# A change to a kernel

A Trainium2 kernel in raw Bass. Each change is traced through the code before it is run; then its result is given, and at the end why.

## The inputs

From the reference program:

~~~python
D_MODEL = 1024
BATCH = 1
SEQ = 1024
DEPTH = 1
HEAD_DIM = 64
D_ATTN = D_MODEL // 2
D_RWKV = D_MODEL - D_ATTN
N_Q_HEADS = D_ATTN // HEAD_DIM
N_KV_HEADS = max(1, N_Q_HEADS // 4)
Q_PER_KV = N_Q_HEADS // N_KV_HEADS
D_KV = N_KV_HEADS * HEAD_DIM
WINDOW = 128
BLOCK = 128
N_BUCKETS = 32
MAX_DISTANCE = 128
N_RWKV_HEADS = D_RWKV // HEAD_DIM
LORA_DECAY = 64
LORA_ICLR = 64
LORA_GATE = 128
RWKV_COLS = 3 * D_RWKV + LORA_DECAY + LORA_ICLR + LORA_GATE
RWKV_SPLITS = (D_RWKV, 2 * D_RWKV, 3 * D_RWKV, 3 * D_RWKV + LORA_DECAY, 3 * D_RWKV + LORA_DECAY + LORA_ICLR)
D_IN = D_ATTN + 2 * D_KV + RWKV_COLS
D_FF = 4 * D_MODEL
CONV_WIDTH = 3
NORM_EPS = 1e-6
GN_EPS = 64e-5
NEG_INF = -1e30
CHUNK = 64
D_MIX = D_MODEL
GLA_W = D_MIX // 2
GLA_HEADS = 4
GLA_DV = GLA_W // GLA_HEADS
GLA_DK = GLA_DV // 2
GLA_QK_W = GLA_HEADS * GLA_DK
GLA_GATE_RANK = 16
GLA_GATE_TAU = 16.0
HGRN_W = D_MIX // 4
HGRN_HEADS = 4
HGRN_DV = HGRN_W // HGRN_HEADS
HGRN_DK = 64
SB_HEADS = 4
def setup_inputs(seed=0):
    out = dict(first_inputs(seed))
    for name, value in second_inputs(seed + 1).items():
        if name != "x":
            out[name + "_2"] = value
    return out
def setup_inputs(seed=0):
    import zlib
    import numpy as np
    out = dict(_drawn_inputs(seed))
    spreads = {}
    factors = {'norm_mix_post': 3.331,
     'norm_ffn_pre': 3.561,
     'norm_ffn_post': 43.399,
     'sinks': 26.303,
     'ln_x_g': 3.662,
     'ln_x_b': 3.699,
     'conv_b': 3.426,
     'b_ada_2': 5.946,
     'w_gla_gate2_2': 3.281,
     'b_gla_gate_2': 8.0,
     'gla_norm_w_2': 72.068,
     'hgrn_norm_w_2': 96.241}
    for name, (base, spread) in spreads.items():
        noise = np.random.default_rng([zlib.crc32(name.encode()), seed]).standard_normal(out[name].shape)
        drawn = base * np.exp(spread * noise) if base else spread * noise
        out[name] = __import__('jax').numpy.asarray(drawn.astype(out[name].dtype))
    for name, factor in factors.items():
        out[name] = (out[name] * factor).astype(out[name].dtype)
    return out
~~~

## The kernel

This version passes the check below. Parts that the changes do not touch are left out, as marked.

~~~python
from contextlib import ExitStack, contextmanager
import numpy as np
import concourse.bass as bass
from concourse import mybir
ACT = mybir.ActivationFunctionType
ALU = mybir.AluOpType
F32 = mybir.dt.float32
F32R = mybir.dt.float32r
U32 = mybir.dt.uint32
AX_X = mybir.AxisListType.X
P = 128
T = 1024
D = 1024
KT = D // P
NB = T // P
RC = 64
# ... lines 17 to 20 left out
SCALE = 64 ** -0.5
N_BUCKETS, MAX_DISTANCE = 32, 128
G_IN, G_OUT, G_FFN = 0, 20, 28
FFN_GROUPS, GROUP = 4, 8
G_IN2 = G_FFN + FFN_GROUPS * 3 * GROUP
N_GATE2, N_CHAN2, N_TOK2 = 8, 13, 8
G_OUT2 = G_IN2 + N_GATE2 + N_CHAN2 + N_TOK2
# ... lines 28 to 43 left out
        self.eng, self.busy = eng, False
# ... lines 45 to 49 left out
    def wait_ge(self, sem, value):
        self.settle()
        self.eng.wait_ge(sem, value)
# ... lines 53 to 64 left out
def build(nc, dr, stop=99):
    with ExitStack() as ctx:
        sems = {}
        def S(name):
            if name not in sems:
                sems[name] = ctx.enter_context(nc.semaphore(name))
            return sems[name]
        def at(name, shape, unit, dt=F32, off=0):
            return nc.alloc_sbuf_tensor_at(name, shape, dt, offset=BASE + int(unit * UNIT) + off)
# ... lines 74 to 76 left out
        x_hi = at("x_hi", [P, KT, T], 6, F32R)
# ... lines 78 to 83 left out
        def par(name, a=0, n=None, p0=0, p1=P):
            c, w = COL[name]
            return cst[p0:p1, c + a:c + a + (w - a if n is None else n)]
# ... lines 87 to 99 left out
        proj = at("proj", [P, 20, T], 22)
# ... lines 101 to 105 left out
        bias = at("bias", [P, 8, 256], 47)
# ... lines 107 to 138 left out
        o1 = proj[:, 6:10, :]
        rk2 = at("rk2", [P, 4, T], 18)
        oc = at("oc", [P, 2, T], 42)
# ... lines 142 to 147 left out
        gv = at("gv", [P, T], 48)
        x2 = at("x2", [P, KT, T], 22)
        proj2 = at("proj2", [P, N_CHAN2, T], 22)
# ... lines 151 to 156 stand in the diff
        g5 = at("g5", [P, 2, T], 14)
        lbt = at("lbt", [P, 2, T], 16)
        pl = Places((10, 22), (43, 49))
        e7 = pl("e7", [P, 2, 7, 4, P])
        s_m = pl("s_m", [P, 2, 8, P])
        zz = pl("zz", [P, 2, 4, P])
# ... lines 163 to 168 left out
        gmask = pl("gmask", [P, 8, P])
# ... lines 170 to 179 left out
        hn_r = at("hn_r", [P, 96], 45, off=512)
        gate_in = at("gate_in", [P, 2, T], 46)
        y2 = at("y2", [P, KT, T], 22)
        x3 = at("x3", [P, KT, T], 30)
        ps = ctx.enter_context(nc.psum_tensor("ps", [P, 8, 512], F32))
        def pair(b):
            return ps[:, b:b + 2, :].rearrange("p a b -> p (a b)")
        def rs_of(n):
            return pair(4 + 2 * (n % 2))
        sm = {}
        for name, w in (("eps", 1), ("silu_c", 8), ("ada", 24), ("omka", 4), ("kn", 64), ("kinv", 64),
                        ("mx", 8), ("nm", 8), ("es", 8), ("den", 8), ("rec", 8), ("lb_d", 2), ("lb_e", 2), ("lb", 2), ("omlb", 2), ("ecl", 8), ("one", 1), ("took", 1), ("took_v", 1)):
# ... lines 192 to 197 left out
        gate_dram = nc.dram_tensor("gate_spill", (8, P, T), F32).ap()
        sq_of = {0: sq_a, 1: sq_a, 2: sq_a, 3: sq_b, 4: sq_b, 5: sq_a}
        pairs_a, pairs_b, pairs_c = (at(f"pairs_{u}", [P, 2, T], u) for u in (30, 38, 34))
# ... lines 201 to 206 stand in the diff
        @block.sync
        def _(sp):
            def load(g, u):
# ... lines 210 to 212 left out
            with sp.Fori(1, N_TILES // 2) as i:
                for u in range(2):
                    g = sp.snap(2 * i + u)
                    src = dr["wall"][bass.ds(g, 1)]
                    sp.wait_ge(S("w_split"), 2 * i + u - 1)
                    load(src, u).then_inc(S(f"w_in{u}"), 16)
# ... lines 219 to 222 left out
        def _(pool):
            def split(g, u, turn, first=False):
# ... lines 225 to 227 left out
                nc.gpsimd.tensor_tensor(w_hi[:, u, :, :], w_raw[:, u, :, :],
                                        sm["one"].unsqueeze(2).to_broadcast([P, KT, P]), ALU.mult).then_inc(S("w_hi_done"), 1)
                pool.wait_ge(S("w_hi_done"), g + 1)
                nc.gpsimd.tensor_tensor(w_lo[:, u, :, :], w_raw[:, u, :, :], w_hi[:, u, :, :].bitcast(F32),
                                        ALU.subtract).then_inc(S("w_split"), 1)
# ... lines 233 to 242 left out
            def exponents(b, s, first=False):
# ... lines 244 to 249 left out
                for l in range(7):
# ... lines 251 to 253 left out
                    tt(e[:, :, 0:hw], ref, c_[:, :, 0:hw], ALU.subtract).then_inc(S("d_done"), 1)
                    tt(e[:, :, hw:], c_[:, :, hw:], ref, ALU.subtract).then_inc(S("d_done"), 1)
# ... lines 256 to 268 left out
        def _(pe):
# ... lines 270 to 387 left out
            def spread(src, m, b0):
                for t in range(NB):
                    for h in range(2):
                        c = (m * NB + t) * 2 + h
                        last = mm(ps[64 * h:64 * h + 64, b0 + t // 4, (t % 4) * P:(t % 4 + 1) * P],
                                  src[:, c:c + 1].to_broadcast([P, 64]), par("ident"), start=True, stop=True)
                return last
# ... lines 395 to 406 left out
            with pe.Fori(0, 8) as i:
# ... lines 408 to 444 left out
                for s in range(2):
# ... lines 446 to 465 left out
                    for m, q in H2:
                        o = ps[q, 7, m * 64:m * 64 + 64]
                        mm(o, st[q, s, m, :], ar[q, s, m, 1, :], start=True, stop=False)
                        mm(o, u_sb[q, m, :], m1[q, s, m, 64:], start=False, stop=False)
# ... lines 470 to 482 stand in the diff
                              par("mean_half"), start=True, stop=True)
                last.then_inc(S("gn_mm"), 1)
            pe.wait_ge(S("gn_rstd"), 1)
            pe.wait_ge(S("oc_done"), 4)
# ... lines 487 to 498 stand in the diff
            gemm(G_OUT, 0, x_hi, x_lo, parts=("x_lo_done", 8))
            gemm(G_OUT + 1, 1, x_hi, x_lo)
            with pe.Fori(G_OUT // 2 + 1, G_FFN // 2) as i:
                for u in range(2):
                    gemm(2 * i + u, u, x_hi, x_lo)
            norm_sum(1)
            norm_sum(2)
            with pe.Fori(0, FFN_GROUPS) as gr:
                with pe.Fori(0, GROUP) as j:
                    g = pe.snap(G_FFN + 3 * GROUP * gr + 2 * j)
                    for u in range(2):
                        gemm(g + u, u, x_hi, x_lo, parts=None if u else ("x_lo_done", 16))
# ... lines 511 to 518 left out
            gemm(G_IN2, 0, x_hi, x_lo, parts=("x_lo_done", 24))
            gemm(G_IN2 + 1, 1, x_hi, x_lo)
            with pe.Fori(G_IN2 // 2 + 1, (G_IN2 + N_GATE2 + N_CHAN2 - 1) // 2) as i:
                for u in range(2):
                    gemm(2 * i + u, u, x_hi, x_lo)
# ... lines 524 to 529 stand in the diff
                    pe.wait_ge(S("turn_cp"), n)
# ... lines 531 to 536 stand in the diff
            with pe.Fori(1, N_TOK2 // 2 - 1) as i:
                for u in range(2):
                    gemm(2 * i + (g0 + 1 + u), (g0 + 1 + u) % 2, x_hi, x_lo)
                    turn2(2 * i + u, u)
# ... lines 541 to 552 stand in the diff
            def gla_block(b, s, last=False):
                if not last:
                    pe.wait_ge(S("kh_done"), b + 1)
                    pe.wait_ge(S("khT_cp"), b + 1)
                    for m in range(4):
                        i_ = nc.tensor.transpose(ps[:, 6, m * P:(m + 1) * P], kh[:, m, :], par("ident"))
                    i_.then_inc(S("khT_mm"), 1)
                for l in range(8):
                    if l < 7:
                        pe.wait_ge(S("z_done"), 7 * b + l + 1)
                    pe.wait_ge(S("lev_cp"), 8 * b + l + 1)
# ... lines 564 to 575 stand in the diff
                        pe.wait_ge(S("st2_upd"), b + 1)
                        for h in range(4):
                            q = slice(64 * (h % 2), 64 * (h % 2) + 64)
                            mm(ps[q, 7, (h // 2) * P:(h // 2 + 1) * P], kh[:, h // 2, q], v_b[:, s, h, :],
                               start=True, stop=True)
                            i_ = mm(ps[q, 7, 256 + (h // 2) * 64:256 + (h // 2) * 64 + 64], kh[:, 2 + h // 2, q],
                                    v_b[:, s, 4 + h // 2, q], start=True, stop=True)
                        i_.then_inc(S("ds2_mm"), 1)
# ... lines 584 to 591 left out
                for h in range(4):
# ... lines 593 to 595 left out
                    i_ = mm(o, st2[q, 256 + (h // 2) * 64:256 + (h // 2) * 64 + 64], qe[q, s, 2 + h // 2, :],
                            start=False, stop=True)
                i_.then_inc(S("o2_mm"), 1)
# ... lines 599 to 646 left out
            for k in range(6):
                pe.wait_ge(S("hn_sq"), k + 1)
                for t in range(NB):
                    last = mm(ps[:, 0, (k * NB + t) * 2:(k * NB + t) * 2 + 2], sq_h[:, k % 2, t * P:(t + 1) * P],
                              par("mean2") if k < 4 else par("mean_half"), start=True, stop=True)
                last.then_inc(S("hn_mm"), 1)
            pe.wait_ge(S("hn_rstd"), 1)
            for k in range(6):
                if k >= 2:
                    pe.wait_ge(S("hn_out"), k - 1)
                spread(hn_r, k, 2 + 2 * (k % 2)).then_inc(S("hn_bc"), 1)
            if stop <= 5:
                return
            g0 = G_OUT2
            gemm(g0, g0 % 2, x_hi, x_lo, parts=("x_lo_done", 32))
            gemm(g0 + 1, (g0 + 1) % 2, x_hi, x_lo)
            with pe.Fori(1, 4) as i:
                for u in range(2):
                    gemm(2 * i + (g0 + u), (g0 + u) % 2, x_hi, x_lo)
            norm_sum(5)
        @block.scalar
        def _(eng):
            act = InOrder(eng)
            fn = act.op(nc.scalar.activation)
            def copy(out, in_):
                return fn(out, in_, ACT.Copy)
# ... lines 673 to 675 left out
            def norm(n, src, ready):
                for k in range(KT):
# ... lines 678 to 680 left out
                    fn(sq_of[n][:, k % 2, :], src(k), ACT.Square).then_inc(S("norm_sq"), 1)
                act.wait_ge(S("norm_mm"), 4 * n + 4)
                fn(rs_of(n), rs_of(n), ACT.Sqrt, bias=sm["eps"]).then_inc(S("norm_root"), 1)
            def high(n, src, sem):
                for k in range(KT):
                    if sem:
                        act.wait_ge(S(sem), 8 * n + k + 1)
                    copy(x_hi[:, k, :], src(k)).then_inc(S("x_hi_done"), 1)
# ... lines 689 to 699 left out
            fn(sm["silu_c"], par("c"), ACT.Silu).then_inc(S("c_silu"), 1)
            norm(0, lambda k: x_in[:, k, :], lambda k: act.wait_ge(S(f"x_in{k // 4}"), 16))
            act.wait_ge(S("bias_mm"), 1)
            copy(bias_row[0:8, :], ps[0:8, 0, 0:384]).then_inc(S("bias_cp"), 1)
            act.wait_ge(S("bias_cp"), 1)
            act.dma_start(bias_dram, bias_row[0:8, :].unsqueeze(1).to_broadcast([8, P, 384])).then_inc(S("bias_out"), 16)
# ... lines 706 to 711 left out
            for g in range(6):
# ... lines 713 to 715 left out
                copy(proj[:, g, :] if g < 5 else raw[:, 1, :], pair(2 * (g % 2))).then_inc(S("gemm_evac"), 1)
            act.wait_ge(S("turn_mm"), 1)
            copy(proj[:, 5, :], pair(4)).then_inc(S("turn_cp"), 1)
            for g in (6, 7):
                act.wait_ge(S("gemm_mm"), g + 1)
                copy(raw[:, g % 2, :], pair(2 * (g % 2))).then_inc(S("gemm_evac"), 1)
# ... lines 722 to 774 left out
            def key_squares(m):
# ... lines 776 to 778 left out
                fn(tt_[:, m % 2, :], kkn[:, m, :], ACT.Square).then_inc(S("kn_sq"), 1)
            def rates(m):
# ... lines 781 to 784 left out
                fn(kka[:, m, :], pair(2), ACT.Sigmoid, bias=par("a0", m, 1)).then_inc(S("lora_sig"), 1)
# ... lines 786 to 788 left out
            fn(proj[:, 19, :], proj[:, 19, :], ACT.Sigmoid).then_inc(S("lora_act"), 1)
# ... lines 790 to 793 left out
            fn(sm["kn"], ps[:, 4, 0:64], ACT.Sqrt).then_inc(S("kn_sqrt"), 1)
# ... lines 795 to 802 left out
            def prepare(c, s):
# ... lines 804 to 806 left out
                copy(v_ch[:, s, :, :], proj[:, 14:18, t]).then_inc(S("ch_exp"), 1)
            def chunk_pair(i, last=False):
# ... lines 809 to 812 left out
                for l in range(5):
                    for s in range(2):
                        act.wait_ge(S(f"y_mm{s}"), 5 * i + l + 1)
                        copy(y_sb[:, s, :, :], ps[:, 4 * s, 0:256]).then_inc(S(f"y_cp{s}"), 1)
                for s in range(2):
                    c = 2 * i + s
                    act.wait_ge(S("rhs_mm"), c + 1)
                    copy(rhs[:, :, :], ps[:, 6, 0:256]).then_inc(S("rhs_cp"), 1)
# ... lines 821 to 824 left out
                    copy(o1[:, :, bass.ds(c * RC, RC)], ps[:, 7, 0:256].rearrange("p (m t) -> p m t", t=RC))\
# ... lines 826 to 831 left out
                prepare(s, s)
            with act.Fori(0, 7) as i:
                chunk_pair(i)
# ... lines 835 to 840 stand in the diff
                    act.wait_ge(S("gn_mm"), m - 1)
                fn(osq[:, m % 2, :], pair(2 * (m % 2)), ACT.Square).then_inc(S("gn_sq"), 1)
            act.wait_ge(S("gn_var"), 1)
# ... lines 844 to 851 stand in the diff
            def y1_tile(k):
                g = G_OUT + k
                act.wait_ge(S("gemm_mm"), g + 1)
                copy(y1[:, k, :], pair(2 * (g % 2))).then_inc(S("gemm_evac"), 1)
# ... lines 856 to 860 left out
            eng.preload_act_table_set("gelu_apprx_tanh_and_others")
            with act.Fori(0, FFN_GROUPS) as gr:
                with act.Fori(0, GROUP) as j:
                    p = act.snap(GROUP * gr + j)
                    g = act.snap(G_FFN + 3 * GROUP * gr + 2 * j)
                    for u, dst in enumerate((cg, cv)):
# ... lines 867 to 869 left out
                        fn(dst[:, :], pair(2 * u), ACT.Identity, bias=par("conv_b")[:, bass.ds(col, 1)],
                           scale=par("conv_w")[:, bass.ds(128 + col, 1)]).then_inc(S("conv_a"), 1)
                    act.wait_ge(S("gemm_evac"), g + 1)
                    fn(cg[:, :], cg[:, :], ACT.Gelu_apprx_tanh).then_inc(S("gelu"), 1)
                    act.wait_ge(S("prod"), p + 2)
                    copy(f_hi[:, bass.ds(j, 1), :], gv[:, :].unsqueeze(1)).then_inc(S("f_hi_done"), 1)
            act.wait_ge(S("gemm_mm"), G_IN2)
            act.dma_start(x2[:, :, :], x1_dram.rearrange("p (k t) -> p k t", t=T)).then_inc(S("x1_back"), 16)
            act.wait_ge(S("gemm_evac"), G_IN2)
# ... lines 879 to 885 left out
            for k in range(N_GATE2):
                g = G_IN2 + k
                if k >= 2:
                    act.wait_ge(S(f"gate_out{k % 2}"), 16 * (k // 2))
                act.wait_ge(S("gemm_mm"), g + 1)
                fn(gate_st[:, k % 2, :], pair(2 * (g % 2)), ACT.Silu).then_inc(S("gemm_evac"), 1)
                act.wait_ge(S("gemm_evac"), g + 1)
                act.dma_start(gate_dram[k], gate_st[:, k % 2, :]).then_inc(S(f"gate_out{k % 2}"), 16)
            for k in range(N_CHAN2):
                g = G_IN2 + N_GATE2 + k
                act.wait_ge(S("gemm_mm"), g + 1)
                if k in (0, 1, 9, 10):
                    i_ = fn(proj2[:, k, :], pair(2 * (g % 2)), ACT.Copy, scale=SCALE)
# ... lines 899 to 904 stand in the diff
            for k in range(N_TOK2):
                g = G_IN2 + N_GATE2 + N_CHAN2 + k
                act.wait_ge(S("gemm_mm"), g + 1)
# ... lines 908 to 939 stand in the diff
            act.sem_inc(S("o2_cp"), 1)
            act.wait_ge(S("kb_done"), 2)
            def stage(b, s):
                t = bass.ds(b * P, P)
                copy(c_b[:, s, :, :], c4[:, :, t])
                copy(k_b[:, s, :, :], proj2[:, 4:8, t])
                copy(q_b[:, s, :, :], proj2[:, 0:4, t])
                copy(v_b[:, s, :, :], v2[:, 0:6, :, :].rearrange("p j t c -> p j (t c)")[:, :, t]).then_inc(S("blk_stage"), 1)
            def exponentials(b, s, early=False):
                act.wait_ge(S("d_done"), 15 * b + 1)
                fn(e_end[:, :, :], e_end[:, :, :], ACT.Exp)
                fn(qe[:, s, :, :], c_b[:, s, :, :], ACT.Exp).then_inc(S("e_done"), 1)
                for l in range(7):
                    act.wait_ge(S("d_done"), 15 * b + 2 * l + 3)
                    fn(e7[:, s, l, :, :], e7[:, s, l, :, :], ACT.Exp).then_inc(S("e_done"), 1)
                if not early:
                    act.wait_ge(S("st2_upd"), b)
                fn(sm["ecl"][:, 4 * s:4 * s + 4].unsqueeze(2), c_b[:, s, :, P - 1:P], ACT.Exp).then_inc(S("ecl_done"), 1)
            def gla_block(b, s, first=False, last=False):
                if not last:
                    stage(b + 1, 1 - s)
                    act.wait_ge(S("khT_mm"), b + 1)
                    copy(kh[:, :, :], ps[:, 6, :].rearrange("p (m c) -> p m c", c=P)).then_inc(S("khT_cp"), 1)
# ... lines 963 to 965 left out
                for h in range(2):
# ... lines 967 to 969 left out
                    i_ = copy(proj2[q, 4:6, t], ps[q, 4 + h, 256:].rearrange("p (m t) -> p m t", t=P))
                i_.then_inc(S("o2_cp"), 1)
# ... lines 972 to 983 left out
            def soft(n):
# ... lines 985 to 992 left out
                fn(a, a, ACT.Ln, bias=1.0).then_inc(S("sb_ln"), 1)
            def take_out(h):
                act.wait_ge(S("sb_pv"), NB * (h + 1))
                q = slice(64 * (h % 2), 64 * (h % 2) + 64)
                copy(proj2[q, 9 + h // 2, :], pair(4 + 2 * (h // 2))[q, :]).then_inc(S("oc2_cp"), 1)
            soft(0)
            soft(1)
            for n, (h, b) in enumerate(steps):
# ... lines 1001 to 1003 left out
                fn(wts[:, n % 2, b * P:], pair(2 * (n % 2))[:, b * P:], ACT.Exp).then_inc(S("sb_w"), 1)
# ... lines 1005 to 1009 left out
            for k in range(6):
# ... lines 1011 to 1013 left out
                    act.wait_ge(S("o2_cp"), 9)
                fn(sq_h[:, k % 2, :], proj2[:, k, :], ACT.Square).then_inc(S("hn_sq"), 1)
# ... lines 1016 to 1028 stand in the diff
            act.dma_start(x3[:, :, :], x2_dram.rearrange("p (k t) -> p k t", t=T)).then_inc(S("x2_back"), 16)
            def y2_tile(k):
                g = G_OUT2 + k
                act.wait_ge(S("gemm_mm"), g + 1)
                copy(y2[:, k, :], pair(2 * (g % 2))).then_inc(S("gemm_evac"), 1)
# ... lines 1034 to 1040 left out
        def _(eng):
            dve = InOrder(eng)
            tt, ts, stt = (dve.op(f) for f in (nc.vector.tensor_tensor, nc.vector.tensor_scalar,
                                               nc.vector.scalar_tensor_tensor))
            vcopy, memset, reciprocal, scan, reduce_max, copy_pred = (dve.op(f) for f in (
# ... lines 1046 to 1050 left out
            def norm_pair(n, j):
# ... lines 1052 to 1054 left out
                tt(pairs_of[n][:, j % 2, :], sq_of[n][:, 0, :], sq_of[n][:, 1, :], ALU.add).then_inc(S("norm_pair"), 1)
# ... lines 1056 to 1058 left out
            def low(n, k, src):
                dve.wait_ge(S("x_hi_done"), 8 * n + k + 1)
                tt(x_lo[:, k, :], src, x_hi[:, k, :].bitcast(F32), ALU.subtract).then_inc(S("x_lo_done"), 1)
            def apply(n, k, buf, src, gain, shift=None):
                i_ = stt(buf[:, k % 2, :], src(k), gain(k), rs_of(n), ALU.mult, ALU.mult)
                if shift is not None:
                    i_ = ts(buf[:, k % 2, :], buf[:, k % 2, :], shift(k), None, ALU.add)
                i_.then_inc(S("h_done"), 1)
# ... lines 1067 to 1073 left out
            def modulation(n):
# ... lines 1075 to 1077 left out
                if k == 0:
                    i_ = ts(acc, w, sm["silu_c"][:, 0:1], None, ALU.mult)
                else:
                    i_ = stt(acc, w, sm["silu_c"][:, k:k + 1], acc, ALU.mult, ALU.add)
                i_.then_inc(S("ada_acc"), 1)
# ... lines 1083 to 1090 left out
            ts(sm["ada"][:, 8:16], sm["ada"][:, 8:16], 1.0, None, ALU.add).then_inc(S("ada_done"), 1)
            def shift(g, j, s):
                dve.wait_ge(S("gemm_evac"), g + 1)
# ... lines 1094 to 1109 left out
            def attend(b, s, first=False):
                k0 = P if first else 0
                n = 2 * P - k0
                for g in range(2):
# ... lines 1114 to 1117 left out
                    for x in range(2):
                        i_ = stt(sc[:, g, 2 * x:2 * x + 2, k0:],
# ... lines 1120 to 1149 left out
            for m in range(4):
# ... lines 1151 to 1155 left out
                tt(kkn[:, m, :], kkn[:, m, :], pair(5), ALU.mult).then_inc(S("kkn_done"), 1)
# ... lines 1157 to 1167 left out
            def prepare(c, s):
# ... lines 1169 to 1173 left out
                tt(k_ch[:, s, :, :], proj[:, 10:14, t], e_pos[:, s, :, :], ALU.mult).then_inc(S("ch_prep"), 1)
# ... lines 1175 to 1190 left out
            def chunk_pair(i, last=False):
# ... lines 1192 to 1203 left out
                for s in range(2):
# ... lines 1205 to 1211 left out
                    tt(st[:, 1 - s, :, :], st[:, s, :, :], ps[:, 6, 0:256].rearrange("p (m c) -> p m c", c=RC),
                          ALU.add)
                    tt(st[:, 1 - s, :, :], st[:, 1 - s, :, :], e_neg[:, s, :, RC:].to_broadcast([P, 4, RC]),
                       ALU.mult).then_inc(S("st_upd"), 1)
                if not last:
                    prepare(2 * i + 3, 1)
            for s in range(2):
                prepare(s, s)
# ... lines 1220 to 1225 stand in the diff
            dve.wait_ge(S("gn_mm"), 4)
            ts(sm["kn"], ps[:, 4, 0:64], GN_EPS, None, ALU.add)
            reciprocal(sm["kn"], sm["kn"]).then_inc(S("gn_var"), 1)
# ... lines 1229 to 1242 stand in the diff
            dve.wait_ge(S("x_again"), 16)
            for k in range(KT):
                stt(nrm_a[:, k % 2, :], y1[:, k, :], par("g_mix_post", k, 1), rs_of(1), ALU.mult, ALU.mult)
                tt(x1[:, k, :], x1[:, k, :], nrm_a[:, k % 2, :], ALU.add).then_inc(S("x1_done"), 1)
# ... lines 1247 to 1252 left out
            with dve.Fori(0, FFN_GROUPS) as gr:
                with dve.Fori(0, GROUP) as j:
                    p = dve.snap(GROUP * gr + j)
                    g = dve.snap(G_FFN + 3 * GROUP * gr + 2 * j)
                    for u, dst in enumerate((cg, cv)):
# ... lines 1258 to 1261 left out
                        stt(dst[:, 2:], pair(2 * u)[:, 0:T - 2], par("conv_w")[:, bass.ds(col, 1)], dst[:, 2:],
                            ALU.mult, ALU.add).then_inc(S("gemm_evac"), 1)
                    dve.wait_ge(S("gelu"), p + 1)
                    dve.wait_ge(S("gemm_evac"), g + 2)
                    tt(gv[:, :], cg[:, :], cv[:, :], ALU.mult).then_inc(S("prod"), 1)
                    dve.wait_ge(S("f_hi_done"), p + 1)
                    tt(f_lo[:, bass.ds(j, 1), :], gv[:, :].unsqueeze(1), f_hi[:, bass.ds(j, 1), :].bitcast(F32),
                       ALU.subtract).then_inc(S("f_lo_done"), 1)
                with dve.Fori(0, GROUP // 2) as j:
                    g = dve.snap(G_FFN + 3 * GROUP * gr + 2 * GROUP + 2 * j)
                    for u in range(2):
# ... lines 1273 to 1275 left out
                        tt(f, f, pair(2 * u), ALU.add).then_inc(S("gemm_evac"), 1)
# ... lines 1277 to 1280 left out
            for k in range(KT):
                stt(nrm_b[:, k % 2, :], f_acc[:, k, :], par("g_ffn_post", k, 1), rs_of(3), ALU.mult, ALU.mult)
                tt(x2[:, k, :], x2[:, k, :], nrm_b[:, k % 2, :], ALU.add).then_inc(S("x2_done"), 1)
# ... lines 1284 to 1290 left out
            tt(sm["lb_d"], par("lb"), par("lb"), ALU.subtract).then_inc(S("lb_d"), 1)
            dve.wait_ge(S("lb_e"), 1)
            reciprocal(sm["lb"], sm["lb_e"])
# ... lines 1294 to 1319 stand in the diff
                        .then_inc(S("kb_done"), 1)
            dve.wait_ge(S("lsig"), 4)
            dve.wait_ge(S("gmask_in"), 16)
            memset(s_m[:, :, :, :], 0.0)
# ... lines 1324 to 1326 left out
            def update_state(b, s):
# ... lines 1328 to 1330 left out
                for m in range(4):
                    w, at0 = (P, m * P) if m < 2 else (64, 256 + (m - 2) * 64)
                    i_ = stt(st2[:, at0:at0 + w], st2[:, at0:at0 + w], sm["ecl"][:, 4 * s + m:4 * s + m + 1],
                             ps[:, 7, at0:at0 + w], ALU.mult, ALU.add)
                i_.then_inc(S("st2_upd"), 1)
            def gla_block(b, s, first=False, last=False):
                def level_into_scores(l):
# ... lines 1338 to 1351 stand in the diff
                    i_.then_inc(S("lev_cp"), 1)
                dve.wait_ge(S("e_done"), 8 * b + 1)
                dve.wait_ge(S("ds2_mm"), b + 1)
                tt(kh[:, :, :], e_end[:, :, :], k_b[:, s, :, :], ALU.mult).then_inc(S("kh_done"), 1)
                tt(qe[:, s, :, :], qe[:, s, :, :], q_b[:, s, :, :], ALU.mult)
                for l in range(7):
# ... lines 1358 to 1360 left out
                    z, e = blocks(zz[:, l % 2, :, :], 2 * hw), blocks(e7[:, s, l, :, :], 2 * hw)
# ... lines 1362 to 1402 left out
            ts(hn_v[:, :], ps[:, 0, 0:96], EPS, None, ALU.add)
            reciprocal(hn_v[:, :], hn_v[:, :]).then_inc(S("hn_var"), 1)
            dve.wait_ge(S("oc2_cp"), 4)
            for k in range(KT):
                if k < 6:
                    dve.wait_ge(S("hn_bc"), k + 1)
                    w = par("gla_w") if k < 4 else par("hgrn_w")
                    stt(o_a[k], proj2[:, k, :], w, pair(2 + 2 * (k % 2)), ALU.mult, ALU.mult)\
                        .then_inc(S("hn_out"), 1)
                    dve.wait_ge(S("hn_out"), k + 1)
                    src = o_a[k]
                else:
# ... lines 1415 to 1422 stand in the diff
            for k in range(KT):
                dve.wait_ge(S("gemm_evac"), G_OUT2 + k + 1)
                stt(x3[:, k, :], y2[:, k, :], sm["ada"][:, 16 + k:17 + k], x3[:, k, :], ALU.mult, ALU.add)\
# ... lines 1426 to 1429 left out
            for k in range(KT):
                stt(y2[:, k, :], x3[:, k, :], par("final_w", k, 1), rs_of(5), ALU.mult, ALU.mult).then_inc(S("out_done"), 1)
def kernel(**inputs):
# ... lines 1433 to 1472 left out
    w_gla2 = np.zeros((P, 256), np.float32)
# ... lines 1474 to 1477 left out
    values = dict(
# ... lines 1479 to 1485 left out
        lb=cols(f["hgrn_lb_logits_2"][0]), final_w=cols(f["final_norm_w_2"]),
# ... lines 1487 to 1491 left out
        w_gla2=w_gla2, onehot=onehot, rel_bias=rel_bias)
# ... lines 1493 to 1503 left out
    gmask = np.concatenate([lv[64 >> i] for i in range(7)] + [np.eye(P, dtype=bool)], 1).astype(np.float32)
    sbmask = np.concatenate([-(n[:, None] >= n[None, :]).astype(np.float32), -np.ones((P, P), np.float32),
                             (n[:, None] < n[None, :]).astype(np.float32)], 1)
    scan = np.concatenate([np.tile((np.arange(T) % w != 0).astype(np.float32), (P, 1)) for w in (RC, P)], 1)
# ... lines 1508 to 1512 left out
    dr = {k: nc.dram_tensor(k, v.shape, mybir.dt.from_np(v.dtype), kind="ExternalInput").ap() for k, v in arrays.items()}
    dr["out"] = nc.dram_tensor("out", (P, KT * T), F32, kind="ExternalOutput").ap()
# ... lines 1515 to 1517 left out
~~~

## The check

Each version is built for the chip and then run in the instruction-level simulator with its race detector on. The run must end, and the outputs must be finite and agree with the reference within bounds. A version can fail by a data race, a semaphore race, a deadlock, NaN or inf, wrong values, a read of memory that it has not written, or a refusal by the build. The simulator fills memory that was never written with NaN and refuses most reads of bytes that still belong to an earlier tile.

## Change 1, to the kernel above

~~~diff
--- before.py
+++ after.py
@@ -151,6 +151,8 @@
         v2 = at("v2", [P, 8, NB, P], 35)
         gate_st = at("gate_st", [P, 2, T], 43)
         to_turn = at("to_turn", [P, 2, T], 45)
+        ls_t = at("ls_t", [P, 2, T], 43)
+        la = at("la", [P, 2, T], 47)
         c4 = at("c4", [P, 4, T], 6)
         smask2 = at("smask2", [P, T], 10)
         g4 = at("g4", [P, 2, T], 12)
@@ -201,6 +203,8 @@
         pairs_of = {0: pairs_a, 1: pairs_b, 2: pairs_b, 3: pairs_c, 4: pairs_c, 5: pairs_b}
         mix_src = [proj[:, k, :] for k in range(4)] + [o1[:, k, :] for k in range(4)]
         o_a = [proj2[:, k, :] for k in range(6)] + [proj2[:, 9 + k, :] for k in range(2)]
+        def reach(l):
+            return (P // 2, 3 * P // 4)[l] if l < 2 else P
         def blocks(x, w):
             return x.rearrange("p a (n w) -> p (a n) w", w=w)
         block = ctx.enter_context(nc.Block())
@@ -470,13 +474,17 @@
                         last = mm(o, vk_tok[q, s, 0, m, :], m2[q, s, m, 64:], start=False, stop=True)
                     last.then_inc(S("o_mm"), 1)
             pe.wait_ge(S("o_cp"), 17)
-            for m in range(4):
+            def centered(m):
                 if m >= 2:
                     pe.wait_ge(S("oc_done"), m - 1)
                 for h in range(2):
                     last = mm(ps[:, 2 * (m % 2) + h, :], par("center"), o1[:, m, h * 512:(h + 1) * 512],
                               start=True, stop=True)
                 last.then_inc(S("cen_mm"), 1)
+            centered(0)
+            for m in range(4):
+                if m < 3:
+                    centered(m + 1)
                 pe.wait_ge(S("gn_sq"), m + 1)
                 for t in range(NB):
                     last = mm(ps[:, 4, (m * NB + t) * 2:(m * NB + t) * 2 + 2], osq[:, m % 2, t * P:(t + 1) * P],
@@ -487,12 +495,17 @@
             pe.wait_ge(S("rk_back"), 16)
             for m in range(4):
                 if m:
+                    pe.wait_ge(S("inv_used"), m)
+                spread(sm["kinv"], m, 0)
+                if m:
+                    pe.wait_ge(S("bonus_used"), m)
+                for h in range(2):
+                    mm(ps[:, 2 + h, :], par("halves"), rk2[:, m, h * 512:(h + 1) * 512], start=True, stop=True)
+                if m:
                     pe.wait_ge(S("of_done"), m)
-                spread(sm["kinv"], m, 0)
                 for h in range(2):
-                    t = slice(h * 512, (h + 1) * 512)
-                    mm(ps[:, 2 + h, :], par("halves"), rk2[:, m, t], start=True, stop=True)
-                    last = mm(ps[:, 5 + h, :], par("w_gate", m * P, P), proj[:, 19, t], start=True, stop=True)
+                    last = mm(ps[:, 5 + h, :], par("w_gate", m * P, P), proj[:, 19, h * 512:(h + 1) * 512],
+                              start=True, stop=True)
                 last.then_inc(S("fin_mm"), 1)
             if stop <= 3:
                 return
@@ -524,6 +537,12 @@
             g = G_IN2 + N_GATE2 + N_CHAN2 - 1
             gemm(g, g % 2, x_hi, x_lo)
             g0 = g + 1
+            pe.wait_ge(S("gemm_evac"), G_IN2 + N_GATE2 + 9)
+            for m in range(2):
+                for h in range(2):
+                    last = mm(ps[:, 4 + 2 * m + h, :], par("w_gla2", m * P, P, 0, 16), proj2[0:16, 8, h * 512:(h + 1) * 512],
+                              start=True, stop=True)
+                last.then_inc(S("gla_mm"), 1)
             def turn2(n, u, first=False):
                 pe.wait_ge(S("gemm_evac"), n + (g0 + 1))
                 if not first:
@@ -531,6 +550,7 @@
                 turn(to_turn[:, u, :], 4 + 2 * u)
             gemm(g0, g0 % 2, x_hi, x_lo)
             gemm(g0 + 1, (g0 + 1) % 2, x_hi, x_lo)
+            pe.wait_ge(S("gla_cp"), 2)
             turn2(0, 0, first=True)
             gemm(g0 + 2, g0 % 2, x_hi, x_lo)
             turn2(1, 1, first=True)
@@ -541,12 +561,6 @@
             gemm(g0 + N_TOK2 - 1, (g0 + 1) % 2, x_hi, x_lo)
             for n in (N_TOK2 - 2, N_TOK2 - 1):
                 turn2(n, n % 2)
-            pe.wait_ge(S("gemm_evac"), G_OUT2)
-            for m in range(2):
-                for h in range(2):
-                    last = mm(ps[:, 2 * m + h, :], par("w_gla2", m * P, P, 0, 16), proj2[0:16, 8, h * 512:(h + 1) * 512],
-                              start=True, stop=True)
-                last.then_inc(S("gla_mm"), 1)
             pe.wait_ge(S("lsig"), 4)
             pe.sem_inc(S("lev_mm"), 2)
             pe.sem_inc(S("ds2_mm"), 1)
@@ -564,12 +578,13 @@
                     n = P // 2 if l < 7 else P
                     for h in range(8):
                         q = slice(64 * (h % 2), 64 * (h % 2) + 64)
+                        r = reach(l) if h else P
                         if l < 7:
-                            lh = zz[q, l % 2, h // 2, :]
-                            rh = lh.rearrange("p (n w) -> p n w", w=P >> l)[:, :, 64 >> l:]
+                            lh = zz[q, l % 2, h // 2, 0:r]
+                            rh = zz[q, l % 2, h // 2, :].rearrange("p (n w) -> p n w", w=P >> l)[:, :, 64 >> l:]
                         else:
                             lh, rh = k_b[q, s, h // 2, :], q_b[q, s, h // 2, :]
-                        i_ = mm(ps[:, 2 * (l % 2) + h % 2, (h // 2) * n:(h // 2 + 1) * n], lh, rh, start=True, stop=True)
+                        i_ = mm(ps[0:r, 2 * (l % 2) + h % 2, (h // 2) * n:(h // 2 + 1) * n], lh, rh, start=True, stop=True)
                     i_.then_inc(S("lev_mm"), 1)
                     if l == 4 and not last:
                         pe.wait_ge(S("khT_cp"), b + 2)
@@ -835,6 +850,8 @@
             chunk_pair(7, last=True)
             act.wait_ge(S("st_upd"), 17)
             act.dma_start(rk2[:, :, :], rk_dram.rearrange("p (m t) -> p m t", t=T)).then_inc(S("rk_back"), 16)
+            for k in range(4):
+                copy(x_hi[:, k, :], mix_src[k]).then_inc(S("x_hi_done"), 1)
             for m in range(4):
                 act.wait_ge(S("cen_mm"), m + 1)
                 if m >= 2:
@@ -844,8 +861,8 @@
             fn(sm["kinv"], sm["kn"], ACT.Sqrt).then_inc(S("gn_rstd"), 1)
             if stop <= 3:
                 return
-            act.wait_ge(S("of_done"), 4)
-            for k in range(KT):
+            for k in range(4, KT):
+                act.wait_ge(S("of_done"), k - 3)
                 copy(x_hi[:, k, :], mix_src[k]).then_inc(S("x_hi_done"), 1)
             act.wait_ge(S("x_lo_done"), 16)
             act.dma_start(x1[:, :, :], dr["xT"].rearrange("p (k t) -> p k t", t=T)).then_inc(S("x_again"), 16)
@@ -899,6 +916,18 @@
                 else:
                     i_ = fn(proj2[:, k, :], pair(2 * (g % 2)), ACT.Silu if k in (2, 3) else ACT.Copy)
                 i_.then_inc(S("gemm_evac"), 1)
+            for m in range(2):
+                act.wait_ge(S("gla_mm"), m + 1)
+                fn(la[:, m, :], pair(4 + 2 * m), ACT.Identity, bias=par("b_gla", m, 1)).then_inc(S("gla_cp"), 1)
+            act.wait_ge(S("lb_d"), 1)
+            eng.preload_act_table_set("natural_log_exp_and_others")
+            fn(sm["lb_e"], sm["lb_d"], ACT.Exp).then_inc(S("lb_e"), 1)
+            def softplus_part(out, src):
+                fn(out, src, ACT.Abs)
+                fn(out, out, ACT.Exp, scale=-1.0)
+                fn(out, out, ACT.Ln, bias=1.0).then_inc(S("ls_ln"), 1)
+            for u in range(2):
+                act.wait_ge(S(f"gate_out{u}"), 16 * N_GATE2 // 2)
             def turned(n):
                 act.wait_ge(S("turn_mm"), n + 2)
                 copy(v2[:, n, :, :].rearrange("p t c -> p (t c)"), pair(4 + 2 * (n % 2))).then_inc(S("turn_cp"), 1)
@@ -908,32 +937,22 @@
                 copy(to_turn[:, k % 2, :], pair(2 * (g % 2))).then_inc(S("gemm_evac"), 1)
                 if k:
                     turned(k - 1)
+                if k < 2:
+                    softplus_part(ls_t[:, k, :], la[:, k, :])
             turned(N_TOK2 - 1)
             act.wait_ge(S("x_lo_done"), 32)
             act.wait_ge(S("gemm_mm"), G_OUT2)
             act.dma_start(smask2[:, :], dr["scan"][:, T:2 * T]).then_inc(S("smask2_in"), 16)
-            act.wait_ge(S("lb_d"), 1)
-            eng.preload_act_table_set("natural_log_exp_and_others")
-            fn(sm["lb_e"], sm["lb_d"], ACT.Exp).then_inc(S("lb_e"), 1)
-            for m in range(4):
-                if m < 2:
-                    act.wait_ge(S("gla_mm"), 2)
-                    src, b_ = pair(2 * m), par("b_gla", m, 1)
-                else:
-                    act.wait_ge(S("gemm_evac"), G_OUT2)
-                    src, b_ = proj2[:, 4 + m, :], 0.0
-                if m >= 2:
-                    act.wait_ge(S("lsig"), m - 1)
-                fn(g4[:, m % 2, :], src, ACT.Abs, bias=b_)
-                fn(g4[:, m % 2, :], g4[:, m % 2, :], ACT.Exp, scale=-1.0)
-                fn(g4[:, m % 2, :], g4[:, m % 2, :], ACT.Ln, bias=1.0).then_inc(S("ls_ln"), 1)
-                if m >= 2:
-                    fn(lbt[:, m % 2, :], src, ACT.Exp, scale=-1.0).then_inc(S("lbt_exp"), 1)
-                    act.wait_ge(S("lbt_min"), m - 1)
-                    fn(lbt[:, m % 2, :], lbt[:, m % 2, :], ACT.Ln, bias=1.0, scale=sm["lb"][:, m - 2:m - 1])\
-                        .then_inc(S("lbt_ln"), 1)
-                    act.wait_ge(S("fb_read"), m - 1)
-                    fn(src, src, ACT.Sigmoid, scale=-1.0).then_inc(S("kb_sig"), 1)
+            act.wait_ge(S("gemm_evac"), G_OUT2)
+            for m in range(2, 4):
+                src = proj2[:, 4 + m, :]
+                softplus_part(g4[:, m % 2, :], src)
+                fn(lbt[:, m % 2, :], src, ACT.Exp, scale=-1.0).then_inc(S("lbt_exp"), 1)
+                act.wait_ge(S("lbt_min"), m - 1)
+                fn(lbt[:, m % 2, :], lbt[:, m % 2, :], ACT.Ln, bias=1.0, scale=sm["lb"][:, m - 2:m - 1])\
+                    .then_inc(S("lbt_ln"), 1)
+                act.wait_ge(S("fb_read"), m - 1)
+                fn(src, src, ACT.Sigmoid, scale=-1.0).then_inc(S("kb_sig"), 1)
             act.wait_ge(S("lsig"), 4)
             act.dma_start(gmask[:, :, :], dr["gmask"].rearrange("p (l t) -> p l t", t=P)).then_inc(S("gmask_in"), 16)
             act.sem_inc(S("khT_cp"), 1)
@@ -1016,13 +1035,13 @@
             act.wait_ge(S("hn_var"), 1)
             fn(hn_r[:, :], hn_v[:, :], ACT.Sqrt).then_inc(S("hn_rstd"), 1)
             act.wait_ge(S("oc2_cp"), 4)
-            for k in range(KT):
+            for k in range(KT + 2):
                 if k >= 2:
                     act.wait_ge(S("gate_used"), k - 1)
-                act.dma_start(gate_in[:, k % 2, :], gate_dram[k]).then_inc(S(f"gate_back{k % 2}"), 16)
-            for k in range(KT):
-                act.wait_ge(S("gate_used"), k + 1)
-                copy(x_hi[:, k, :], o_a[k]).then_inc(S("x_hi_done"), 1)
+                if k < KT:
+                    act.dma_start(gate_in[:, k % 2, :], gate_dram[k]).then_inc(S(f"gate_back{k % 2}"), 16)
+                if k >= 2:
+                    copy(x_hi[:, k - 2, :], o_a[k - 2]).then_inc(S("x_hi_done"), 1)
             if stop <= 5:
                 return
             act.wait_ge(S("x_lo_done"), 40)
@@ -1220,6 +1239,8 @@
             with dve.Fori(0, 7) as i:
                 chunk_pair(i)
             chunk_pair(7, last=True)
+            for k in range(4):
+                low(1, k, mix_src[k])
             for m in range(4):
                 dve.wait_ge(S("gn_sq"), m + 1)
                 vcopy(o1[:, m, :], pair(2 * (m % 2))).then_inc(S("oc_done"), 1)
@@ -1229,14 +1250,13 @@
             dve.wait_ge(S("oc_done"), 4)
             for m in range(4):
                 dve.wait_ge(S("fin_mm"), m + 1)
-                stt(o1[:, m, :], o1[:, m, :], par("ln_g", m, 1), pair(0), ALU.mult, ALU.mult)
-                tt(oc[:, m % 2, :], pair(2), proj[:, 14 + m, :], ALU.mult)
+                stt(o1[:, m, :], o1[:, m, :], par("ln_g", m, 1), pair(0), ALU.mult, ALU.mult).then_inc(S("inv_used"), 1)
+                tt(oc[:, m % 2, :], pair(2), proj[:, 14 + m, :], ALU.mult).then_inc(S("bonus_used"), 1)
                 stt(o1[:, m, :], o1[:, m, :], par("ln_b", m, 1), oc[:, m % 2, :], ALU.add, ALU.add)
                 tt(o1[:, m, :], o1[:, m, :], pair(5), ALU.mult).then_inc(S("of_done"), 1)
-            if stop <= 3:
-                return
-            for k in range(KT):
-                low(1, k, mix_src[k])
+                if m:
+                    low(1, 3 + m, mix_src[3 + m])
+            low(1, 7, mix_src[7])
             for j in range(4):
                 norm_pair(1, j)
             norm_inverse(1)
@@ -1294,26 +1314,24 @@
             tt(sm["lb_e"], sm["lb"], sm["lb_e"], ALU.mult)
             tt(sm["lb"], sm["lb_e"], sm["lb_e"], ALU.subtract)
             ts(sm["omlb"], sm["lb"], -1.0, 1.0, ALU.mult, ALU.add)
+            for m in range(2):
+                dve.wait_ge(S("ls_ln"), m + 1)
+                ts(la[:, m, :], la[:, m, :], 0.0, None, ALU.min)
+                tt(la[:, m, :], la[:, m, :], ls_t[:, m, :], ALU.subtract)
+                ts(la[:, m, :], la[:, m, :], 1.0 / 16.0, None, ALU.mult)
             dve.wait_ge(S("smask2_in"), 16)
             for m in range(4):
-                dve.wait_ge(S("ls_ln"), m + 1)
                 if m < 2:
-                    src, b_ = pair(2 * m), par("b_gla", m, 1)
+                    decay = la[:, m, :]
                 else:
-                    src, b_ = proj2[:, 4 + m, :], 0.0
-                ts(g5[:, m % 2, :], src, b_, 0.0, ALU.add, ALU.min)
-                if m < 2:
-                    tt(g5[:, m % 2, :], g5[:, m % 2, :], g4[:, m % 2, :], ALU.subtract)
-                    ts(g5[:, m % 2, :], g5[:, m % 2, :], 1.0 / 16.0, None, ALU.mult)
-                else:
+                    decay, src = g5[:, m % 2, :], proj2[:, 4 + m, :]
+                    dve.wait_ge(S("ls_ln"), m + 1)
+                    stt(decay, src, 0.0, g4[:, m % 2, :], ALU.min, ALU.subtract).then_inc(S("fb_read"), 1)
                     dve.wait_ge(S("lbt_exp"), m - 1)
                     ts(lbt[:, m % 2, :], lbt[:, m % 2, :], 1e18, None, ALU.min).then_inc(S("lbt_min"), 1)
-                    tt(g5[:, m % 2, :], g5[:, m % 2, :], g4[:, m % 2, :], ALU.subtract).then_inc(S("fb_read"), 1)
-                    dve.wait_ge(S("fb_read"), m - 1)
                     dve.wait_ge(S("lbt_ln"), m - 1)
-                    tt(g5[:, m % 2, :], g5[:, m % 2, :], lbt[:, m % 2, :], ALU.add)
-                scan(c4[:, m, :], smask2[:, :], g5[:, m % 2, :], 0.0, ALU.mult, ALU.add)\
-                    .then_inc(S("lsig"), 1)
+                    tt(decay, decay, lbt[:, m % 2, :], ALU.add)
+                scan(c4[:, m, :], smask2[:, :], decay, 0.0, ALU.mult, ALU.add).then_inc(S("lsig"), 1)
                 if m >= 2:
                     dve.wait_ge(S("kb_sig"), m - 1)
                     ts(proj2[:, 4 + m, :], proj2[:, 4 + m, :], sm["omlb"][:, m - 2:m - 1], None, ALU.mult)\
@@ -1338,14 +1356,15 @@
                     dve.wait_ge(S("lev_mm"), 8 * b + l + 3)
                     ts(sm["took_v"], sm["one"], 1.0, None, ALU.mult)
                     for x in range(2):
-                        out, mask = s_m[:, s, 4 * x:4 * x + 4, :], gmask[:, l:l + 1, :].bitcast(U32)
+                        r = slice(0, reach(l))
+                        out, mask = s_m[r, s, 4 * x:4 * x + 4, :], gmask[r, l:l + 1, :].bitcast(U32)
                         if l < 7:
                             w = P >> l
                             n = P // w
                             i_ = copy_pred(
                                 out.rearrange("p h (n w) -> p h n w", w=w)[:, :, :, w // 2:],
-                                mask.rearrange("p h (n w) -> p h n w", w=w)[:, :, :, w // 2:].to_broadcast([P, 4, n, w // 2]),
-                                ps[:, 2 * (l % 2) + x, 0:256].rearrange("p (h n w) -> p h n w", h=4, n=n))
+                                mask.rearrange("p h (n w) -> p h n w", w=w)[:, :, :, w // 2:].to_broadcast([reach(l), 4, n, w // 2]),
+                                ps[r, 2 * (l % 2) + x, 0:256].rearrange("p (h n w) -> p h n w", h=4, n=n))
                         else:
                             i_ = copy_pred(out, mask.to_broadcast([P, 4, P]),
                                            ps[:, 2 * (l % 2) + x, :].rearrange("p (h t) -> p h t", t=P))
@@ -1415,8 +1434,9 @@
                     src = proj2[:, 9 + k - 6, :]
                 dve.wait_ge(S(f"gate_back{k % 2}"), 16 * (k // 2 + 1))
                 tt(o_a[k], src, gate_in[:, k % 2, :], ALU.mult).then_inc(S("gate_used"), 1)
-            for k in range(KT):
-                low(4, k, o_a[k])
+                if k:
+                    low(4, k - 1, o_a[k - 1])
+            low(4, KT - 1, o_a[KT - 1])
             if stop <= 5:
                 return
             dve.wait_ge(S("x2_back"), 16)
~~~

### Trace

1. Hunks in order.
   - New `ls_t` (units 43-45) and `la` (47-49).
   - New `reach(l)`: 64, 96, then 128.
   - PE group norm: `centered(m)` runs one tile ahead, in pairs 0 and 2.
   - PE finish: new semaphores `inv_used` and `bonus_used` beside `of_done`; banks 0-1, 2-3, 5-6.
   - PE: GLA gate product moves before the token gemms, to banks 4-7; `gla_cp` is new.
   - Level matmuls are narrowed to `r` rows.
   - ACT: `x_hi` tiles 0-3 are copied early, 4-7 after each `of_done`.
   - ACT: `la`, the table preload and softplus move; the output-gate DMAs and `x_hi` copies merge.
   - DVE: early `low(1, k)`, new increments, decay rewritten, predicated copies narrowed, `low(4, k-1)` inside the gate loop.

2. Does `centered` overwrite a tile still being read? `centered(2)` writes pair 0 after `oc_done` 1. That is the DVE `vcopy` of pair(0), itself behind `gn_sq` 1, ACT's read. `centered(3)` waits for 2. ACT at m=2 needs `cen_mm` 3, which PE issues before it waits `gn_sq` 2. There is no cycle, and `oc_done` closes the bank reuse.

3. Early `low(1, k)` for k=0..3 waits `x_hi_done` 9..12, made by ACT before its group-norm loop, so neither engine blocks. `rk2` is at 18-22. If `x_lo` occupies 14-22 (its line is left out), `low(1,4)` would overwrite `rk2[:,0]`. DVE runs it at m=1 after `fin_mm` 2, so PE has read `rk2[:,0]` and `rk2[:,1]`. `low(1,7)` waits `x_hi_done` 16, behind `of_done` 4 and `fin_mm` 4.

4. Finish loop inside itself. At m=1 PE waits `inv_used` 1 (DVE has read pair(0)), `bonus_used` 1 (pair(2)) and `of_done` 1 (pair(5)). At m=3 it waits for 3 of each. These cover reuse between iterations. DVE chains such as `oc` into the next `stt` go through the same `InOrder` ops as before. A later `.then_inc` cannot change what the op emitted at its call.

5. What follows m=3 on PE? After `last.then_inc(S("fin_mm"), 1)`, count 4, comes `gemm(G_OUT, 0, x_hi, x_lo, parts=("x_lo_done", 8))`. G_OUT=20, and `y1_tile` reads `pair(2 * (g % 2))` = pair(0), so this gemm writes banks 0-1. Those banks hold the m=3 `spread(sm["kinv"], 3, 0)`. DVE reads them in `stt(... pair(0) ...)` only after `fin_mm` 4, which then gives `inv_used` 4. No printed PE line waits for `inv_used` 4.

6. Does the gemm's own wait cover it? Previously every `low(1, k)` came after the whole finish loop, so even `x_lo_done` 9 implied that pair(0) had been read. Now DVE reaches 9..12 before the group norm and 13, 14 after m=1 and m=2. The argument `parts=("x_lo_done", 8)` gives a base of 8 to which a tile index is added; counts run `8 * n + k + 1`. The body of `gemm` is left out. Read as a wait per K tile, its first matmuls need 9, already met, and the evacuation counts for banks 0-1 are also old. PE then writes bank 0 while DVE reads it after `fin_mm` 4. A single wait for count 16 before any matmul would close this, but the name `parts` speaks against that.

7. The same shape at the last projection. G_OUT2 = 28+96+8+13+8 = 153, odd, so `gemm(g0, g0 % 2, ..., parts=("x_lo_done", 32))` writes pair(2). PE spreads k=4 into pair(2), then k=5 into pair(4) after `hn_out` 4, then starts the gemm. Count 33 now comes from `low(4, 0)` at k=1 in DVE's loop. The k=4 read of pair(2) is `hn_out` 5, for which PE never waits. In the old order count 33 followed all eight gated tiles. This is a second instance with the same dependence on `gemm`.

8. Output-gate loop: could it block? DVE k=2 needs `gate_back0` 32; ACT starts that DMA after `gate_used` 1. `low(4,1)` needs `x_hi_done` 34, from ACT at k=3 after `gate_used` 2. The last, 40, comes at k=9 after `gate_used` 8. Slot `k % 2` is reloaded only after tile k-2 is gated. It runs to the end.

9. GLA gate: `proj2[:, 8]` is evacuated at count G_IN2+8+9, exactly the wait. Pairs 4 and 6 are free of gemm banks 0-3, and the norm there was consumed before `x_lo_done` 32. ACT's two copies give `gla_cp` 2, and PE waits for it before `turn2` overwrites bank 4. ACT needs `gla_mm` after 13 evacuations, all produced before PE blocks. `lb_d` is incremented by DVE before its wait on `lb_e`.

10. `ls_t` overlays `gate_st`. Four DMAs per slot give 64 = `16 * N_GATE2 // 2`, and ACT waits for both slots. `to_turn` ends at 47, where `la` begins. `ls_ln` runs 1,2 from the token loop and 3,4 from m=2,3; DVE waits match. `(src min 0) - g4` equals the old expression. ACT's Sigmoid in place follows `fb_read`, attached to the reader of `src`. `lbt_min` and `lbt_ln` form no cycle.

11. `reach`: at level 0 keys are rows 0-63; at level 1 they are 0-31 and 64-95, within 96; level 2 ends at 112, so 128. Rows above lie outside the mask. Operands narrow together: `ps[r]`, `gmask[r]`, the broadcast of `reach(l)`. PSUM rows left unwritten at h>0 are not read.

12. The remaining places hold; steps 5 and 7 do not, given a per-tile wait. The Trainium skill's PSUM page says a TensorE write and a VectorE read in one bank and quadrant need a semaphore between them. Step 5 is met first, on every schedule, because counts 9..12 precede `fin_mm` 4. The forecast is an unordered PE write against a DVE read of banks 0-1, the one reservation being the omitted body of `gemm`.

Verdict before the run: it fails with a data race (chance of passing: 22 in 100).

### Result

The version failed with a data race.

~~~text
PsumBankConflict: PSUM bank conflict (core 0): DVE READ(ps) and the earlier PE WRITE(ps) both use PSUM bank 0, partitions 0-31, and nothing orders them: the earlier instruction is PE instruction #5036 and engine DVE is only synchronized with PE instructions through #5031.
Prior Instruction I-1894 :  PE Matmult out=[dt.float32@ps_set:[[4096, 128], [1, 512]]] in=[dt.float32r@x_hi_52_set:[[8192, 128], [1, 512]], dt.float32r@w_lo_51_set:[[2048, 128], [1, 128]]] start_tensor_calc=False stop_tensor_calc=False tile_size=(128, 128) tile_position=(0, 0) 
Current Instruction I-7633 : DVE TensorScalarPtr wait:S[fin_mm]>=4 out=[dt.float32@proj_63_set+9216:[[20480, 128], [1, 1024]]] in=[dt.float32@proj_63_set+9216:[[20480, 128], [1, 1024]], dt.float32@cst_56_set+69:[[2445, 128], [1, 1]], dt.float32@ps_set:[[4096, 128], [1, 1024]]] op0=AluOpType.mult reverse0=False op1=AluOpType.mult reverse1=False apply_transpose=False is_tensor_scalar_addr=False is_scalar_tensor_tensor=True is_tensor_tensor_scan=False negate_second_output=False  update:S[inv_used]++1
~~~

## Trying a fix

Steps 5 and 6 found it: PE #5036 (I-1894), a product of x_hi and w_lo, writes bank 0 while DVE I-7633, which waits for fin_mm 4 and increments inv_used, reads ps. DVE's knowledge of PE ends at #5031. Step 7's twin on pair(2) needs its own wait.

~~~diff
--- before.py
+++ after.py
@@ -510,5 +510,7 @@
             if stop <= 3:
                 return
+            pe.wait_ge(S("inv_used"), 4)
             gemm(G_OUT, 0, x_hi, x_lo, parts=("x_lo_done", 8))
+            pe.wait_ge(S("bonus_used"), 4)
             gemm(G_OUT + 1, 1, x_hi, x_lo)
             with pe.Fori(G_OUT // 2 + 1, G_FFN // 2) as i:
@@ -674,4 +676,5 @@
                 return
             g0 = G_OUT2
+            pe.wait_ge(S("hn_out"), 5)
             gemm(g0, g0 % 2, x_hi, x_lo, parts=("x_lo_done", 32))
             gemm(g0 + 1, (g0 + 1) % 2, x_hi, x_lo)
~~~

PE now enters banks 0-1 after the fourth inv_used, banks 2-3 after the fourth bonus_used, and the last projection's pair(2) after hn_out 5. DVE makes each count without needing the product held back, so no cycle arises. The counts total 4, 4 and 6. The remaining risk is a second fault hidden behind the first, in overlays or waits among the left-out lines of gemm and the buffers. Chance of passing: 83 in 100.

The patched version passed the check.

The patched version passed, though it was not run on a chip. The wait on `inv_used` 4 cures the reuse of banks 0-1 and keeps the early tiles. It gives up the overlap of the first output products with that last read. The wait on `bonus_used` 4 is likely redundant. The first output gemm already needs the last `x_lo` tile, count 16, which DVE makes after its last read of pair(2), and PE issues the second gemm after the first. This rests on the left-out body of `gemm`, and no run without that wait is shown. The wait on `hn_out` 5 was not tested alone, so the run does not prove it needed. Spreading into pairs 4 and 6 behind `oc2_cp` 4, with DVE reading there, is another way to mend that.

## Why change 1 failed

The Trainium skill's PSUM page decides the case: accesses by two engines to one bank and quadrant need a semaphore between them. If they overlap on a chip, it raises PSUM_COLLISION and the reader mostly gets wrong data. That overlap was not run. Here the product also writes the very bytes that DVE has still to read, so even without an overlap in time a write that lands first gives DVE wrong values. Before change 1, every `low(1, k)` followed the whole finish loop, and so followed the last reads of both pairs.

The trace in hindsight. The forecast was right, and steps 5 and 6 decided it. Step 6 rested on the left-out body of `gemm`; the result settles that its waits do not order this read.

Step 7 named a second place, where PE had waited only for `hn_out` 4. That race is likely but was not shown by a run: the check stopped earlier on the failing version, and the patched version already waits for `hn_out` 5 there.

To carry over. When operand preparation is moved ahead of a loop that still reads PSUM, check what else its semaphore counts implied: for each bank the next matmul writes, find a wait that covers the last iteration's read, not only the reads up to the one before it.
